# A change to a kernel

A Trainium2 kernel in Tile. Each change is traced through the code before it is run; then its result is given, and at the end why.

## The inputs

From the reference program:

~~~python
D_MODEL = 1024
BATCH = 1
SEQ = 256
DEPTH = 4
CHUNK = 64
Q_BLOCK = 128
N_MIXERS = 3
RMS_EPS = 1e-6
DA_HEADS = D_MODEL // 128
DA_HEAD_DIM = 64
DA_V_DIM = 2 * DA_HEAD_DIM
ROPE_THETA = 500000.0
ROPE_DIM = DA_HEAD_DIM // 4
CONV_KERNEL = 31
GDN_K_HEADS = D_MODEL // 128
GDN_V_HEADS = 2 * GDN_K_HEADS
GDN_HEAD_DIM = 128
GDN_CONV = 4
GDN_KEY_DIM = GDN_K_HEADS * GDN_HEAD_DIM
GDN_VAL_DIM = GDN_V_HEADS * GDN_HEAD_DIM
GDN_IN_DIM = 2 * GDN_KEY_DIM + 2 * GDN_VAL_DIM + 2 * GDN_V_HEADS
D_FF = 256 * ((8 * D_MODEL // 3 + 255) // 256)
FFN_CONV = 3
N_ATTN = (DEPTH + 2) // 3
N_CONVM = (DEPTH + 1) // 3
N_GDN = DEPTH // 3
kernel_name = "hybrid_diffattn_conformer_gdn_trunk"
~~~

The reference program's inputs, by name, type and shape:

~~~text
x: float32 [1, 256, 1024]
positions: int32 [1, 256]
norm_mix: float32 [4, 1024]
norm_ffn: float32 [4, 1024]
norm_final: float32 [1024]
attn_w_qkv: float32 [2, 1024, 3072]
attn_lambda: float32 [2, 4, 64]
attn_subln: float32 [2, 128]
attn_w_o: float32 [2, 1024, 1024]
conv_w_in: float32 [1, 1024, 2048]
conv_b_in: float32 [1, 2048]
conv_dw: float32 [1, 31, 1024]
conv_dw_b: float32 [1, 1024]
conv_ln_g: float32 [1, 1024]
conv_ln_b: float32 [1, 1024]
conv_w_out: float32 [1, 1024, 1024]
conv_b_out: float32 [1, 1024]
gdn_w_in: float32 [1, 1024, 6176]
gdn_conv: float32 [1, 4, 4096]
gdn_a_log: float32 [1, 16]
gdn_dt_bias: float32 [1, 16]
gdn_norm: float32 [1, 128]
gdn_w_o: float32 [1, 2048, 1024]
ffn_w_in: float32 [4, 1024, 5632]
ffn_dw: float32 [4, 3, 5632]
ffn_dw_b: float32 [4, 5632]
ffn_w_out: float32 [4, 2816, 1024]
~~~

## The kernel

This version passes the check below. Parts that the changes do not touch are left out, as marked.

~~~python
import math
from contextlib import ExitStack
import concourse.bass as bass
import concourse.tile as tile
from concourse import mybir
from concourse._compat import with_exitstack
F32 = mybir.dt.float32
F32R = mybir.dt.float32r
I32 = mybir.dt.int32
AF = mybir.ActivationFunctionType
ALU = mybir.AluOpType
AX = mybir.AxisListType
D = 1024
S = 256
P = 128
KC = D // P
DFF = 2816
NP_ = DFF // P
HEADS = 8
VH = 16
RMS_EPS = 1e-6
LN_EPS = 1e-5
SUB_EPS = 1e-5
L2_EPS = 1e-6
ROPE_THETA = 500000.0
DEPTH = 4
RB = 5
N_RAW = 5
PE_TAPS = 11
PE_TAPS_LAST = 12
POOL_TAPS = 5
LAG = 2
TAIL = 4
WAIT = {"ba": 2, "ba1": 2, "ba2": 1, "ba3": 1, "k0": 2, "k": 1, "q0": 2, "q": 1, "v": 2,
        "x0": 31, "xn": 2, "x": 1, "x1": 1, "t": 1, "t1": 1, "m0": 1, "m1": 1, "m2": 1, "m3": 1,
        "s0": 1, "s1": 1, "s2": 1, "s3": 1, "s4": 2, "s5": 1}
def lambda_init_fn(layer):
    return 0.8 - 0.6 * math.exp(-0.3 * layer)
class Cols:
    def __init__(self):
        self.n = 0
        self.at = {}
    def add(self, name, n):
        self.at[name] = self.n
        self.n += n
    def __getitem__(self, name):
        return self.at[name]
COLS = Cols()
# ... lines 49 to 64 left out
C_ID, C_LE, C_GT, C_ONE, C_HALF = 0, P, 2 * P, 3 * P, 3 * P + P
N_CONST = C_HALF + 16
def gdn_order():
    order = [("k", i) for i in range(8)] + [("z", i) for i in range(16)]
    order += [("v", i) for i in range(16)]
    for g in range(4):
        order += [("q", 2 * g), ("q", 2 * g + 1)]
        if g > 1:
            order += [("o", 2 * g - 4), ("o", 2 * g - 3)]
    order += [("o", i) for i in range(4, VH - TAIL)]
    return order
@with_exitstack
def trunk(ctx: ExitStack, tc: tile.TileContext, xT, pos, wst, wba, params, consts, rows, lamp, out, layers=None, mark=None):
    nc = tc.nc
    ve, ac, gp, pe = nc.vector, nc.scalar, nc.gpsimd, nc.tensor
    layers = layers or [(i, j) for i in range(DEPTH) for j in (0, 1)]
    const = ctx.enter_context(tc.tile_pool(name="const", bufs=1))
    resid = ctx.enter_context(tc.tile_pool(name="resid", bufs=1))
    wpool = ctx.enter_context(tc.tile_pool(name="wpool", bufs=1))
    small = ctx.enter_context(tc.tile_pool(name="small", bufs=2))
    wk = ctx.enter_context(tc.tile_pool(name="wk", bufs=4, space=bass.MemoryType.PSUM))
    accp = ctx.enter_context(tc.tile_pool(name="accp", bufs=1, space=bass.MemoryType.PSUM))
    def bank(name="ps"):
        return wk.tile([P, 512], F32, name=name, tag="wk")
    h = resid.tile([P, KC, S], F32, name="h")
    hsrc = xT.rearrange("(k p) t -> p k t", p=P)
    prm = const.tile([P, COLS.n], F32, name="prm")
    nsplit = COLS["conv_b_in"]
    nc.sync.dma_start(out=prm[:, :nsplit], in_=params[:, :nsplit])
    cst = const.tile([P, N_CONST], F32, name="cst")
    rw = const.tile([P, 32], F32, name="rw")
    class Stream:
        def __init__(self):
            self.done = 0
            self.raw = None
            self.units = {}
            self.total = wst.shape[0]
        def upto(self, k, parts=1):
            n = 1024 // parts
            while self.done <= min(k, self.total - 1):
                u = self.done
                src = wpool.tile([P, 1024], F32, name="wraw", tag="wraw", bufs=N_RAW)
                hi = wpool.tile([P, 1024], F32R, name="whi", tag="whi", bufs=RB)
                lo = wpool.tile([P, 1024], F32R, name="wlo", tag="wlo", bufs=RB)
                for q in range(parts):
                    nc.sync.dma_start(out=src[:, q * n:(q + 1) * n], in_=wst[u, :, q * n:(q + 1) * n])
                for q in range(parts):
                    qs = slice(q * n, (q + 1) * n)
                    ac.copy(hi[:, qs], src[:, qs])
                    ve.tensor_tensor(lo[:, qs], src[:, qs], hi[:, qs].bitcast(F32), ALU.subtract)
                self.units[u] = (hi, lo)
                self.done += 1
        def take(self, first, n=1):
            self.upto(first + RB - 1)
            got = [self.units[first + i] for i in range(n)]
            return got
    st = Stream()
    pos_unit = [0]
    def nxt(n=1):
        got = st.take(pos_unit[0], n)
        pos_unit[0] += n
        return got
    ident = cst[:, C_ID:C_ID + P]
    tri_le = cst[:, C_LE:C_LE + P]
    tri_gt = cst[:, C_GT:C_GT + P]
# ... lines 130 to 132 left out
    def col(name, i):
        c = COLS[name] + i
        return prm[:, c:c + 1]
    def bc(ap, n):
        return ap.unsqueeze(1).to_broadcast([ap.shape[0], n, ap.shape[1]])
    def bcl(ap, n):
        return ap.unsqueeze(2).to_broadcast([ap.shape[0], ap.shape[1], n])
    xh = resid.tile([P, KC, S], F32R, name="xh")
    xl = resid.tile([P, KC, S], F32R, name="xl")
    rs_bc = resid.tile([P, S], F32, name="rs_bc")
    rs_tok = resid.tile([P, 2], F32, name="rs_tok")
    state = {}
    def norm_bank(b, gname, goff):
        norm_split(b, gname, goff)
        norm_sq(b)
    def norm_split(b, gname, goff):
        for f in (2 * b, 2 * b + 1):
            g = col(gname, goff + f)
            ac.activation(xh[:, f], h[:, f], AF.Identity, scale=g)
            ve.scalar_tensor_tensor(xl[:, f], h[:, f], g, xh[:, f].bitcast(F32), ALU.mult, ALU.subtract)
    def norm_sq(b):
        hb = h[:, 2 * b:2 * b + 2]
        if b == 0:
            state["sq"] = small.tile([P, 2, S], F32, name="sqacc", tag="sqacc", bufs=1)
            state["sqs"] = [state["sq"]]
            ac.activation(state["sq"], hb, AF.Square)
        else:
            sq = small.tile([P, 2, S], F32, name="sq", tag="sq", bufs=1)
            ac.activation(sq, hb, AF.Square)
            if b == 3:
                state["sqs"].append(sq)
            else:
                ve.tensor_tensor(state["sq"], state["sq"], sq, ALU.add)
    def token_rstd(ps, eps, dst):
        t = small.tile([P, 2], F32, name="ms", tag="ms")
        ve.tensor_scalar(t, ps, eps, None, ALU.add)
        gp.tensor_tensor(dst, t, neg_half[:, 0:2], ALU.pow)
    def row_bc(src, dst=None):
        ps = bank("psr")
        for tb in range(2):
            pe.matmul(ps[:, tb * P:(tb + 1) * P], src[:, tb:tb + 1].to_broadcast([P, P]), ident, start=True, stop=True)
        if dst is None:
            return ps[:, 0:S]
        ac.copy(dst, ps[:, 0:S])
    def norm_stat():
        ps = bank("psn")
        for n, sq in enumerate(state["sqs"]):
            for tb in range(2):
                for f in range(2):
                    pe.matmul(ps[:, tb:tb + 1], sq[:, f, tb * P:(tb + 1) * P], ones_n[:, 0:1], start=(n == 0 and tb == 0 and f == 0), stop=(n == 1 and tb == 1 and f == 1))
        token_rstd(ps[:, 0:2], RMS_EPS, rs_tok)
    def split_act(pool, a, name, bufs):
        hi = pool.tile(list(a.shape), F32R, name=name + "h", tag=name + "h", bufs=bufs)
        lo = pool.tile(list(a.shape), F32R, name=name + "l", tag=name + "l", bufs=bufs)
        ac.copy(hi, a)
        ve.tensor_tensor(lo, a, hi.bitcast(F32), ALU.subtract)
        return hi, lo
    def mm3(o, w, x, start, stop):
        pe.matmul(o, w[0], x[0], start=start, stop=False)
        pe.matmul(o, w[0], x[1], start=False, stop=False)
        pe.matmul(o, w[1], x[0], start=False, stop=stop)
    def feat_proj(o, unit):
        wh, wl = (u.rearrange("p (k f) -> p k f", k=KC) for u in unit)
        for k in range(KC):
            mm3(o, (wh[:, k], wl[:, k]), (xh[:, k], xl[:, k]), k == 0, k == KC - 1)
    def pair_proj(ps, units):
        ws = [[u.rearrange("p (k f) -> p k f", k=KC) for u in unit] for unit in units]
        for k in range(KC):
            for n, (wh, wl) in enumerate(ws):
                o = ps[:, n * S:(n + 1) * S]
                pe.matmul(o, wh[:, k], xh[:, k], start=(k == 0 and n == 0), stop=False)
                pe.matmul(o, wh[:, k], xl[:, k], start=False, stop=False)
                pe.matmul(o, wl[:, k], xh[:, k], start=False, stop=(k == KC - 1 and n == 1))
    class Out:
        def __init__(self, n, bias=None):
            self.acc = [accp.tile([P, 2, S], F32, name=f"acc{b}", tag=f"acc{b}") for b in range(4)]
            self.n = n
            self.done = [0] * 4
            self.bias = bias
        def add(self, b, unit, a):
            wh, wl = (u.rearrange("p (b f) -> p b f", b=KC) for u in unit)
            i = self.done[b]
            for f in range(2):
                fb = 2 * b + f
                mm3(self.acc[b][:, f], (wh[:, fb], wl[:, fb]), a, i == 0 and f == 0, False)
            self.done[b] += 1
        def drain(self, b):
            hb = h[:, 2 * b:2 * b + 2]
            if self.bias is None:
                ve.tensor_tensor(hb, self.acc[b], hb, ALU.add)
            else:
                for f in range(2):
                    ve.scalar_tensor_tensor(h[:, 2 * b + f], self.acc[b][:, f], col(self.bias, 2 * b + f), h[:, 2 * b + f], ALU.add, ALU.add)
        def finish(self, acts, after):
            for b in range(4):
                wh, wl = (u.rearrange("p (q f) -> p q f", q=TAIL) for u in nxt()[0])
                for q, a in enumerate(acts):
                    for f in range(2):
                        fs = slice(f * P, (f + 1) * P)
                        mm3(self.acc[b][:, f], (wh[:, q, fs], wl[:, q, fs]), a, False, q == TAIL - 1 and f == 1)
                self.drain(b)
                after(b)
    def drive(main, sides, flags):
        while main:
            if all(n in flags for n in main[0][0]):
                main.pop(0)[1]()
            for sd in list(sides):
                sd[0] -= 1
                if sd[0] <= 0:
                    try:
                        sd[0] = next(sd[1])
                    except StopIteration:
                        sides.remove(sd)
    def ffn(i, after):
        with ExitStack() as es:
            pool = es.enter_context(tc.tile_pool(name=f"ffn{i}", bufs=3))
# ... lines 249 to 251 left out
            def up_proj(p):
                ps = bank("psu")
                if p == 0:
                    pair_proj(ps, nxt(2))
                    norm_stat()
                    return ps
                for gv in range(2):
                    feat_proj(ps[:, gv * S:(gv + 1) * S], nxt()[0])
                    if p == 1 and gv == 0:
                        row_bc(rs_tok, rs_bc)
                return ps
            def up_act(p, ps):
                s = pool.tile([P, 2, S], F32, name="fs")
                ve.tensor_tensor(s, ps.rearrange("p (g t) -> p g t", g=2), bc(rs_bc, 2), ALU.mult)
                y = pool.tile([P, 2, S], F32, name="fy")
                for gv in range(2):
                    c = (i * NP_ + p) * 6 + gv * 3
                    ac.activation(y[:, gv], s[:, gv], AF.Identity, scale=col("ffn_dw", c + 2), bias=col("ffn_dw_b", (i * NP_ + p) * 2 + gv))
                for j in (1, 2):
                    for gv in range(2):
                        c = (i * NP_ + p) * 6 + gv * 3
                        ve.scalar_tensor_tensor(y[:, gv, j:], s[:, gv, :S - j], col("ffn_dw", c + 2 - j), y[:, gv, j:], ALU.mult, ALU.add)
                sg = pool.tile([P, S], F32, name="fsg")
                ac.activation(sg, y[:, 0], AF.Silu)
                a = pool.tile([P, S], F32, name="fa")
                ve.tensor_tensor(a, sg, y[:, 1], ALU.mult)
                acts[p] = split_act(pool, a, "fact", 8)
            def down(p):
                u = nxt()[0]
                for b in range(4):
                    o.add(b, u, acts[p])
            for step in ffn_order():
                if step[0] == "up":
                    pss[step[1]] = up_proj(step[1])
                    if step[1] == 0:
                        continue
                    for p in ((0, 1) if step[1] == 1 else (step[1],)):
                        up_act(p, pss.pop(p))
                elif step[0] == "down":
                    down(step[1])
                else:
                    o.finish([acts[p] for p in range(step[1], NP_)], after)
    def rope_tables(rp, rope_c, rope_s):
        pos_i = rp.tile([P, S], I32, name="pos_i")
        nc.sync.dma_start(out=pos_i, in_=pos.to_broadcast([P, S]))
        ang = rp.tile([P, S], F32, name="ang")
        ve.tensor_copy(ang, pos_i)
        ve.tensor_scalar(ang, ang, col("inv", 0), None, ALU.mult)
        kk = rp.tile([P, S], F32, name="kk")
        magic = 12582912.0
        for big in (4096.0, 1.0):
# ... lines 303 to 309 left out
            ve.tensor_scalar(kk, ang, 1.0 / (2.0 * math.pi * big), magic, ALU.mult, ALU.add)
            ve.tensor_scalar(kk, kk, magic, None, ALU.subtract)
            for c in parts:
                ve.scalar_tensor_tensor(ang, kk, -c * big, ang, ALU.mult, ALU.add)
        pi = 3.1415925
        ve.tensor_scalar(ang, ang, pi, -pi, ALU.min, ALU.max)
        ve.scalar_tensor_tensor(kk, ang, -1.0, ang, ALU.mult, ALU.min)
        ve.tensor_scalar(kk, kk, math.pi / 2.0, None, ALU.add)
        ac.activation(rope_c, kk, AF.Sin)
        ac.activation(rope_s, ang, AF.Sin)
        ve.tensor_scalar(rope_s, rope_s, col("sgn", 0), None, ALU.mult)
    def attn(i, j, after):
        li = lambda_init_fn(i)
        with ExitStack() as es:
            pool = es.enter_context(tc.tile_pool(name=f"attn{i}", bufs=2))
            one = es.enter_context(tc.tile_pool(name=f"attn1{i}", bufs=1))
            cosr = one.tile([P, S], F32, name="cosr")
            sinr = one.tile([P, S], F32, name="sinr")
            rope_tables(one, cosr, sinr)
            v = one.tile([P, 2, D], F32, name="v")
            subl = one.tile([P, 1], F32, name="subl")
            ve.tensor_scalar(subl, col("subln", j), 1.0 - li, None, ALU.mult)
            lp = one.tile([P, 4, 64], F32, name="lp")
            nc.sync.dma_start(out=lp.rearrange("p a b -> p (a b)"), in_=lamp[j:j + 1].to_broadcast([P, 256]))
            lpp = one.tile([P, 2, 64], F32, name="lpp")
            lpv = lp.rearrange("p (a b) d -> p a b d", b=2)
            ve.tensor_tensor(lpp, lpv[:, :, 0], lpv[:, :, 1], ALU.mult)
            lsum = one.tile([P, 2], F32, name="lsum")
            ve.tensor_reduce(lsum, lpp, AX.X, ALU.add)
            lexp = one.tile([P, 2], F32, name="lexp")
            ac.activation(lexp, lsum, AF.Exp)
            nlam = one.tile([P, 1], F32, name="nlam")
# ... lines 342 to 346 left out
            def vproj(half, q):
                def main():
# ... lines 349 to 351 left out
                    wh, wl = (u.rearrange("p (k f) -> p k f", k=2) for u in nxt()[0])
                    for tb in range(2):
                        ts = slice(tb * P, (tb + 1) * P)
                        for k2 in range(2):
                            k = 2 * q + k2
                            mm3(pv[tb], (xh[:, k, ts], xl[:, k, ts]), (wh[:, k2], wl[:, k2]), k == 0, k == KC - 1)
                    if half == 0 and q == 2:
                        norm_stat()
                    if q == 3:
                        if half == 0:
                            row_bc(rs_tok, rs_bc)
                            ve.tensor_tensor(cosr, cosr, rs_bc, ALU.mult)
                            ve.tensor_tensor(sinr, sinr, rs_bc, ALU.mult)
                        for tb in range(2):
                            ac.activation(v[:, tb, half * 512:(half + 1) * 512], pv[tb], AF.Copy, scale=rs_tok[:, tb:tb + 1])
                        flags.add(("v", half))
                return main
            def qk(hd, z):
                def main():
# ... lines 371 to 376 left out
                    raw = pool.tile([P, 2, S], F32, name="qkraw")
                    ac.copy(raw.rearrange("p a t -> p (a t)"), ps)
                    sh = pool.tile([P, 2, S], F32, name="qksh")
                    ve.stream_shuffle(sh.rearrange("p a t -> p (a t)"), raw.rearrange("p a t -> p (a t)"), list(range(8, 16)) + list(range(8)) + list(range(16, 32)))
                    ve.tensor_tensor(sh, sh, bc(sinr, 2), ALU.mult)
                    rot = pool.tile([P, 2, S], F32, name="qkrot", bufs=3)
                    ve.tensor_tensor(rot, raw, bc(cosr, 2), ALU.mult)
                    ve.tensor_tensor(rot, rot, sh, ALU.add)
                    sides.append([3, core(hd, rot)])
                return main
            def core(hd, rot):
                def cbank(name, n):
                    if hd < HEADS // 2:
                        return accp.tile([P, 512], F32, name=name, tag=f"acc{n}")
                    return bank(name)
                def tiny(name, *shape):
                    return pool.tile([P, *shape], F32, name=name, bufs=6)
                pss = [accp.tile([P, 512], F32, name="psc", tag=f"acc{m}") for m in range(2)]
# ... lines 395 to 402 left out
                pr = pool.tile([P, 2, 2, S], F32, name="pr", bufs=5)
                for m in range(2):
                    ve.memset(pss[m][0:64].rearrange("p (a b) -> p a b", b=S)[:, :, 64:128], -1e30)
                    for qb in range(2):
                        ve.tensor_reduce(mx[:, qb, m:m + 1], pss[m][:, qb * P:(2 * qb + 1) * P], AX.X, ALU.max)
                ve.tensor_scalar(nmx, mx, -0.125, None, ALU.mult)
                for m in range(2):
                    for qb in range(2):
                        nk = (qb + 1) * P
                        ac.activation(pr[:, qb, m, 0:nk], pss[m][:, qb * P:qb * P + nk], AF.Exp, bias=nmx[:, qb, m:m + 1], scale=0.125, accum_out=sums[:, qb, m:m + 1])
                rs = tiny("rsum", 2, 2)
                ve.reciprocal(rs, sums)
                cc = tiny("cc", 2)
                ve.scalar_tensor_tensor(cc, sums[:, :, 0], nlam, rs[:, :, 1], ALU.mult, ALU.mult)
                for qb in range(2):
                    nk = (qb + 1) * P
# ... lines 419 to 423 left out
                for qb in range(2):
                    for kb in range(qb + 1):
                        n = (qb + kb) * P
                        pe.transpose(out=pt[:, n:n + P], in_=pr[:, qb, 0, kb * P:(kb + 1) * P], identity=ident)
                at = pool.tile([P, 3, P], F32, name="at")
                ac.copy(at.rearrange("p a q -> p (a q)"), pt[:, 0:384])
# ... lines 430 to 435 left out
                os = pool.tile([P, 2, P], F32, name="os")
                for qb in range(2):
                    ac.activation(os[:, qb], po[:, qb * P:(qb + 1) * P], AF.Square, scale=rs[:, qb, 0:1], accum_out=ss[:, qb:qb + 1])
                t = tiny("st", 2)
                ve.tensor_scalar(t, ss, 1.0 / P, SUB_EPS, ALU.mult, ALU.add)
                gp.tensor_tensor(t, t, neg_half[:, 0:2], ALU.pow)
                sc = tiny("sc", 2)
                ve.tensor_tensor(sc, t, rs[:, :, 0], ALU.mult)
                for qb in range(2):
                    ac.activation(os[:, qb], po[:, qb * P:(qb + 1) * P], AF.Copy, scale=sc[:, qb:qb + 1])
                yield 1
                pT = cbank("poT", 2)
                for qb in range(2):
                    pe.transpose(out=pT[:, qb * P:(qb + 1) * P], in_=os[:, qb], identity=ident)
                oh = pool.tile([P, S], F32R, name="oh", bufs=HEADS)
                ol = pool.tile([P, S], F32R, name="ol", bufs=HEADS)
                ac.activation(oh, pT[:, 0:S], AF.Identity, scale=subl)
                ve.scalar_tensor_tensor(ol, pT[:, 0:S], subl, oh.bitcast(F32), ALU.mult, ALU.subtract)
                acts[hd] = (oh, ol)
                flags.add(("o", hd))
            def down(hd):
                def main():
                    if hd == 0:
                        store["out"] = Out(HEADS)
                    u = nxt()[0]
                    for b in range(4):
                        store["out"].add(b, u, acts[hd])
                return main
            def fin():
                store["out"].finish([acts[hd] for hd in range(HEADS - TAIL, HEADS)], after)
            main = [((), vproj(0, q)) for q in range(4)]
            main += [((), qk(hd, z)) for hd in range(HEADS) for z in range(2)]
            main += [((), vproj(1, q)) for q in range(4)]
            main += [((("o", hd),), down(hd)) for hd in range(HEADS - TAIL)]
            main.append((tuple(("o", hd) for hd in range(HEADS)), fin))
            drive(main, sides, flags)
    def conformer(after):
        with ExitStack() as es:
            pool = es.enter_context(tc.tile_pool(name="cf", bufs=2))
            one = es.enter_context(tc.tile_pool(name="cf1", bufs=1))
            c = one.tile([P, KC, S], F32, name="cc")
            psum = accp.tile([P, 512], F32, name="psum", tag="acc0")
            ptok = accp.tile([P, 512], F32, name="ptok", tag="acc1")
            m0 = one.tile([P, S], F32, name="m0")
            us = {}
            sqs = {}
            def glu(b):
                ps = bank("pcu")
                if b == 0:
                    pair_proj(ps, nxt(2))
                    norm_stat()
                    us[0] = ps
                    return
                for gv in range(2):
                    feat_proj(ps[:, gv * S:(gv + 1) * S], nxt()[0])
                    if b == 1 and gv == 0:
                        row_bc(rs_tok, rs_bc)
                if b == 1:
                    glu_act(0, us.pop(0))
                glu_act(b, ps)
            def glu_act(b, ps):
                s = pool.tile([P, 2, S], F32, name="cs")
                ve.tensor_tensor(s, ps.rearrange("p (g t) -> p g t", g=2), bc(rs_bc, 2), ALU.mult)
                sg = pool.tile([P, S], F32, name="csg")
                ac.activation(sg, s[:, 1], AF.Sigmoid, bias=col("conv_b_in", KC + b))
                u = pool.tile([P, 30 + S], F32, name="cu", bufs=3)
                gp.memset(u[:, 0:30], 0.0)
                ve.scalar_tensor_tensor(u[:, 30:], s[:, 0], col("conv_b_in", b), sg, ALU.add, ALU.mult)
                us[b] = u
            def conv(b):
# ... lines 506 to 508 left out
                for n, j in enumerate(range(npe)):
                    dg = pool.tile([P, P], F32, name="dg", bufs=6)
# ... lines 511 to 517 left out
                ya, yc = (pool.tile([P, S], F32, name=f"cy{n}") for n in range(2))
                acc = accp.tile([P, 2, S], F32, name="cyp", tag=f"acc{2 + b % 2}")
                def tap(j, out, y, op=ALU.add):
                    ve.scalar_tensor_tensor(out, u[:, j:j + S], col("conv_dw", b * 31 + j), y, ALU.mult, op)
                ac.activation(ya, u[:, 30:], AF.Identity, scale=col("conv_dw", b * 31 + 30), bias=col("conv_dw_b", b))
                ac.activation(yc, u[:, 29:29 + S], AF.Copy, scale=col("conv_dw", b * 31 + 29))
                for j in range(npe, npo):
                    t = pool.tile([P, S], F32, name="ct", bufs=3)
# ... lines 526 to 540 left out
            def shift():
                pm = bank("pm0")
                pe.matmul(pm[:, 0:S], ones_n, c[:, 0], start=True, stop=True)
                ac.activation(m0, pm[:, 0:S], AF.Copy, scale=float(KC))
            def square(b):
                if b < 2:
                    ve.tensor_tensor(c[:, b], c[:, b], m0, ALU.subtract)
                sqs[b] = pool.tile([P, S], F32, name="csq", bufs=3)
                ac.activation(sqs[b], c[:, b], AF.Square)
            def stat(b):
# ... lines 551 to 557 left out
                if b == KC - 2:
                    row = one.tile([1, 512], F32, name="crow")
# ... lines 560 to 574 left out
            st4 = one.tile([P, 4], F32, name="cst4")
            mm = one.tile([P, 2], F32, name="cmm")
            tk = one.tile([P, 2], F32, name="ctk")
# ... lines 578 to 588 left out
            for b in range(KC):
                nrm = pool.tile([P, S], F32, name="cnrm")
                ve.tensor_tensor(nrm, c[:, b], pr[:, 0:S], ALU.mult)
                ve.tensor_tensor(nrm, nrm, pr[:, S:2 * S], ALU.subtract)
                a = pool.tile([P, S], F32, name="ca")
# ... lines 594 to 600 left out
    def gdn(after):
        NS = 32
        with ExitStack() as es:
            one = es.enter_context(tc.tile_pool(name="gd1", bufs=1))
            pool = es.enter_context(tc.tile_pool(name="gdw", bufs=2))
            LU = one.tile([P, NS, P], F32, name="LU")
            D0 = one.tile([P, NS, P], F32, name="D0")
            kT = one.tile([P, HEADS, S], F32, name="kT")
            v = one.tile([P, 2, VH, P], F32, name="gv")
            zs = one.tile([P, 2, VH, P], F32, name="zs")
# ... lines 611 to 614 left out
            def w2k(tag, *shape, dt=F32, src=None, bufs=2):
                n = 1
                for d in shape:
                    n *= d
                t = (src or pool).tile([P, 512], dt, name=tag, tag=tag, bufs=bufs)[:, 0:n]
                if len(shape) == 2:
                    t = t.rearrange("p (a b) -> p a b", b=shape[1])
                return t
            def tiny(name, *shape):
                return one.tile([P, *shape], F32, name=name)
            def two(x):
                return x.unsqueeze(3).to_broadcast([P, 2, x.shape[2], 2])
            def q4(ps):
                return ps.rearrange("p (a b) -> p a b", a=4)
            def flat(x):
                return x.rearrange("p a b -> p (a b)")
# ... lines 631 to 636 left out
            def ba_main():
                wb = one.tile([P, KC * 32], F32, name="wb")
# ... lines 639 to 649 left out
            def ba_chain():
# ... lines 651 to 678 left out
                for half in range(2):
                    for q in (2 * half, 2 * half + 1):
                        for c in range(2):
# ... lines 682 to 684 left out
                            ps = accp.tile([P, 512], F32, name="pE", tag=f"acc{t}")
# ... lines 686 to 689 left out
                    yield WAIT["ba3"]
            def conv(src, base, dst, act=True):
                s = w2k("wA", 2, S)
                ve.tensor_tensor(s, src, bc(rs_bc, 2), ALU.mult)
                y = w2k("wB", 2, S) if dst is None else dst
                for n in range(2):
                    ac.activation(y[:, n], s[:, n], AF.Identity, scale=col("gdn_conv", (base + n) * 4 + 3))
                for j in (1, 2, 3):
                    for n in range(2):
                        ve.scalar_tensor_tensor(y[:, n, j:], s[:, n, :S - j], col("gdn_conv", (base + n) * 4 + 3 - j), y[:, n, j:], ALU.mult, ALU.add)
                if act:
                    ac.activation(y, y, AF.Silu)
                return y
            def proj(kind, n):
                def main():
# ... lines 705 to 717 left out
                    if kind == "k":
                        dst = kT[:, n - 1:n + 1]
                        conv(ps.rearrange("p (g t) -> p g t", g=2), 8 + n - 1, dst, False)
                        sides.append([WAIT["k0"], k_post(n - 1)])
                    elif kind == "v":
                        for r in range(2):
                            ac.copy(flat(v[:, r, n - 1:n + 1]), ps[:, r * S:(r + 1) * S])
                        flags.add(("raw", n // 2))
                    else:
                        qT = store["gsc"].tile([P, 2, S], F32, name="qT", bufs=3)
# ... lines 728 to 731 left out
            def square(x):
                sq = w2k("wC", 2, S)
                ac.activation(sq, x, AF.Square)
                return sq
            def sumsq(sq, ps):
                for n in range(2):
                    for tb in range(2):
                        pe.matmul(ps[:, 2 * tb + n:2 * tb + n + 1], sq[:, n, tb * P:(tb + 1) * P], one_col, start=True, stop=True)
            def k_post(kh):
                hs = slice(kh, kh + 2)
# ... lines 742 to 749 left out
                ssk = tiny(f"ssk{kh}", 2, 2)
                ve.tensor_scalar(flat(ssk), ps, L2_EPS, None, ALU.add)
                rk = tiny(f"rk{kh}", 2, 2)
                gp.tensor_tensor(flat(rk), flat(ssk), neg_half[:, 0:4], ALU.pow)
# ... lines 754 to 762 left out
                gm = w2k("wD", 4, P)
                ve.tensor_tensor(gm, q4(ps), bc(tri_le, 4), ALU.mult)
                for n in range(2):
                    for c in range(2):
# ... lines 767 to 771 left out
            def v_chain():
                while "X0" not in flags:
                    yield 1
                pend = None
                for m in range(HEADS + 1):
                    while m < HEADS and ("raw", m) not in flags:
                        yield 1
                    if m < HEADS:
                        vT = conv(v[:, :, 2 * m:2 * m + 2].rearrange("p a b c -> p a (b c)"), 16 + 2 * m, None)
                    if pend is not None:
                        n, x = pend
                        pt = bank("pvt")
                        for tb in range(2):
                            for r in range(2):
                                pe.transpose(out=pt[:, (2 * tb + r) * P:(2 * tb + r + 1) * P], in_=x[:, r, tb * P:(tb + 1) * P], identity=ident)
                        for tb in range(2):
                            ac.activation(flat(v[:, tb, n:n + 2]), pt[:, tb * S:(tb + 1) * S], AF.Copy, scale=rinv[:, tb, n // 2:n // 2 + 1])
                        flags.add(("v", n // 4, n % 4 // 2))
                    pend = (2 * m, vT)
                    yield WAIT["v"]
            def zproj(n):
                def main():
                    gq, q = n // 4, n % 4
                    if q == 0:
                        store["z"] = [accp.tile([P, 512], F32, name="pz", tag=f"acc{2 + tb}") for tb in range(2)]
                    psz = store["z"]
                    wh, wl = (u.rearrange("p (k f) -> p k f", k=2) for u in nxt()[0])
                    for tb in range(2):
                        ts = slice(tb * P, (tb + 1) * P)
                        for k2 in range(2):
                            k = 2 * q + k2
                            mm3(psz[tb], (xh[:, k, ts], xl[:, k, ts]), (wh[:, k2], wl[:, k2]), k == 0, k == KC - 1)
                    if q == 3:
                        for tb in range(2):
                            ac.activation(flat(zs[:, tb, 4 * gq:4 * gq + 4]), psz[tb], AF.Silu, scale=rs_tok[:, tb:tb + 1])
                        flags.add(("z", gq))
                return main
            def tri_chain():
# ... lines 810 to 812 left out
                tri = es2.enter_context(tc.tile_pool(name="gtri", bufs=1))
                Ls = tri.tile([P, 32, 32], F32, name="Ls")
                X = tri.tile([P, 32, 32], F32, name="X")
                T2 = tri.tile([P, NS, 64], F32, name="T2")
# ... lines 817 to 823 left out
                for j in range(31):
                    n, m = 31 - j, j + 1
                    tmp = tri.tile([P, 512], F32, name="ltmp", tag="l2k", bufs=2)
# ... lines 827 to 842 left out
                def l1a(g16):
                    py = bank("py")
                    for s in range(2):
                        r0, r1 = 64 * s, 64 * s + 32
                        for n in range(16):
                            sy = g16 * 16 + n
                            pe.matmul(py[r1:r1 + 32, 32 * n:32 * n + 32], LU[r0:r0 + 32, sy, r1:r1 + 32], T2[r0:r0 + 32, sy, 0:32], start=True, stop=True)
                    ysb = tri.tile([P, 512], F32, name="ysb", tag="l2k", bufs=2).rearrange("p (a b) -> p a b", b=32)
                    for s in range(2):
                        r1 = 64 * s + 32
                        ac.activation(flat(ysb[r1:r1 + 32]), py[r1:r1 + 32], AF.Copy, scale=-1.0)
                    return ysb
                def l1b(g16, ysb):
# ... lines 856 to 869 left out
                def l2a(g8):
                    py = bank("py2")
                    for n in range(8):
                        sy = g8 * 8 + n
                        pe.matmul(py[64:128, 64 * n:64 * n + 64], LU[0:64, sy, 64:128], T2[0:64, sy], start=True, stop=True)
                    ysb = tri.tile([P, 512], F32, name="ysb2", tag="l2k", bufs=2).rearrange("p (a b) -> p a b", b=64)
                    ac.activation(flat(ysb[64:128]), py[64:128], AF.Copy, scale=-1.0)
                    return ysb
                def l2b(g8, ysb):
                    pu = bank("pu2")
                    for n in range(8):
                        sy = g8 * 8 + n
                        pe.matmul(pu[0:64, 64 * n:64 * n + 64], ysb[64:128, n], LU[64:128, sy, 64:128], start=True, stop=True)
                    ac.copy(LU[0:64, g8 * 8:g8 * 8 + 8, 64:128], pu[0:64].rearrange("p (a b) -> p a b", b=64))
# ... lines 884 to 900 left out
                store["gsc"] = es.enter_context(tc.tile_pool(name="gsc", bufs=2))
                flags.add("T")
            def q_post(n, qT):
# ... lines 904 to 907 left out
                ssq = tiny(f"ssq{n}", 2, 2)
                ve.tensor_scalar(flat(ssq), pss[:, 0:4], L2_EPS, None, ALU.add)
                gp.tensor_tensor(flat(ssq), flat(ssq), neg_half[:, 0:4], ALU.pow)
                rqs = tiny(f"rqs{n}", 2, 4)
                ve.tensor_scalar(rqs.rearrange(v4, r=2), two(ssq), P ** -0.5, None, ALU.mult)
                rq2 = tiny(f"rq2{n}", 2, 4)
                ve.scalar_tensor_tensor(rq2, rqs, 1.0 / P, rqs, ALU.mult, ALU.mult)
# ... lines 915 to 920 left out
                am = w2k("wD", 4, P)
                ve.tensor_tensor(am, q4(ps), bc(tri_le, 4), ALU.mult)
                for m in range(2):
                    for c in range(2):
                        s0 = c * VH + 2 * (n + m)
                        ve.tensor_tensor(D0[:, s0:s0 + 2], bc(am[:, 2 * m + c], 2), D0[:, s0:s0 + 2], ALU.mult)
                yield 1
                pkt = bank("pkt")
                for m in range(2):
                    pe.transpose(out=pkt[:, m * P:(m + 1) * P], in_=kT[:, n + m, 0:P], identity=ident)
                ac.copy(kT[:, n:n + 2, 0:P], pkt[:, 0:S].rearrange("p (a b) -> p a b", a=2))
                flags.add(("q", n // 2))
            acts = {}
            def gate(c, hg, src):
                rqs, rq2 = store["rq", hg // 4]
                ss = small.tile([P, 4], F32, name="gss", tag="gss")
                junk = w2k("wC", 4, P)
                for n in range(4):
                    ac.activation(junk[:, n], src[:, n], AF.Square, accum_out=ss[:, n:n + 1])
                t = small.tile([P, 4], F32, name="gtt", tag="gtt")
                ve.tensor_tensor(t, ss, rq2[:, c], ALU.mult)
                ve.tensor_scalar(t, t, RMS_EPS, None, ALU.add)
                gp.tensor_tensor(t, t, neg_half[:, 0:4], ALU.pow)
                sc2 = small.tile([P, 4], F32, name="gs2", tag="gs2")
                ve.tensor_tensor(sc2, t, rqs[:, c], ALU.mult)
                for n in range(4):
                    ve.scalar_tensor_tensor(zs[:, c, hg + n], src[:, n], sc2[:, n:n + 1], zs[:, c, hg + n], ALU.mult, ALU.mult)
            def scan(i):
                hg = 4 * i
# ... lines 950 to 955 left out
                for n in range(4):
                    pe.matmul(pv[:, n * P:(n + 1) * P], LU[:, hg + n], v[:, 0, hg + n], start=True, stop=True)
                vn = w2k("wE", 4, P, src=sc_, bufs=3)
                ve.tensor_tensor(vn, q4(pv), bcl(sj[:, 0, hs], P), ALU.mult)
                vne = w2k("wC", 4, P)
                for n in range(4):
                    ac.activation(vne[:, n], vn[:, n], AF.Copy, scale=eg[:, 1, 0, hg + n:hg + n + 1])
                yield WAIT["s0"]
                pS = bank("pS")
# ... lines 965 to 979 left out
                for m in range(2):
                    pe.matmul(pq[:, m * S:(m + 1) * S], qT[:, m, P:S], flat(St[:, 2 * m:2 * m + 2]), start=True, stop=True)
                qS = w2k("wE", 4, P, src=sc_, bufs=3)
                for n in range(4):
                    ac.activation(qS[:, n], pq[:, n * P:(n + 1) * P], AF.Copy, scale=eg[:, 0, 1, hg + n:hg + n + 1])
                yield WAIT["s2"]
                flags.add(("s", i))
                pv = bank("pv1")
                for n in range(4):
                    pe.matmul(pv[:, n * P:(n + 1) * P], LU[:, VH + hg + n], v[:, 1, hg + n], start=True, stop=True)
                vn = w2k("wE", 4, P, src=sc_, bufs=3)
                ve.tensor_tensor(vn, q4(pv), bcl(sj[:, 1, hs], P), ALU.mult)
                yield WAIT["s3"]
# ... lines 993 to 998 left out
                for m in range(2):
# ... lines 1000 to 1002 left out
                    for r in range(2):
                        for tb in range(2):
                            pe.transpose(out=pt[:, (2 * r + tb) * P:(2 * r + tb + 1) * P], in_=zs[:, tb, hg + 2 * m + r], identity=ident)
                    oh = sc_.tile([P, 2, S], F32R, name="goh", bufs=2)
                    ol = sc_.tile([P, 2, S], F32R, name="gol", bufs=2)
                    pt3 = pt.rearrange("p (a b) -> p a b", a=2)
                    gcol = col("gdn_norm", 0)
                    ac.activation(oh, pt3, AF.Identity, scale=gcol)
                    ve.scalar_tensor_tensor(ol, pt3, gcol, oh.bitcast(F32), ALU.mult, ALU.subtract)
                    for r in range(2):
                        acts[hg + 2 * m + r] = (oh[:, r], ol[:, r])
                    flags.add(("o", i, m))
                    yield WAIT["s5"]
            def down(n):
                def main():
                    if "out" not in store:
                        store["out"] = Out(VH)
                    u = nxt()[0]
                    for b in range(4):
                        store["out"].add(b, u, acts[n])
                    flags.add(("d", n))
                return main
            def fin():
                store["out"].finish([acts[n] for n in range(VH - TAIL, VH)], after)
            main = []
            steps = {"k": proj, "v": proj, "q": proj, "z": zproj, "o": down}
            needs = {"q": lambda n: ("T",), "o": lambda n: (("o", n // 4, n % 4 // 2),)}
            for kind, n in gdn_order():
                step = steps[kind](kind, n) if steps[kind] is proj else steps[kind](n)
                main.append((needs[kind](n) if kind in needs else (), step))
            main.append(((("o", 3, 1),), fin))
            sides += [[1, tri_chain()], [1, v_chain()]] + [[1, scan(i)] for i in range(4)]
            drive(main, sides, flags)
    def names(k):
        if k >= len(layers):
            return "norm_final", 0
        i, s = layers[k]
        return ("norm_ffn" if s else "norm_mix"), i * KC
    def after_of(k):
        nm, off = names(k + 1)
        def last(b):
            norm_sq(b)
            for f in (2 * b, 2 * b + 1):
                ac.activation(h[:, f], h[:, f], AF.Identity, scale=col(nm, f))
        return last if k + 1 == len(layers) else lambda b: norm_bank(b, nm, off)
    warm = small.tile([P, P], F32, name="warm", tag="warm", bufs=1)
    ve.memset(warm, 0.0)
    ac.copy(small.tile([P, 1], F32, name="warm1", tag="warm1", bufs=1), warm[:, 0:1])
    ps = bank("psw")
    for n in range(3):
        pe.matmul(ps.rearrange("p (a b) -> p a b", a=4), warm, bc(warm, 4), start=True, stop=True)
    nm, off = names(0)
    for b in range(4):
        nc.sync.dma_start(out=h[:, 2 * b:2 * b + 2], in_=hsrc[:, 2 * b:2 * b + 2])
        norm_split(b, nm, off)
        st.upto(b, 2 if b == 0 else 1)
        norm_sq(b)
    nc.sync.dma_start(out=cst, in_=consts)
    st.upto(4)
    nc.sync.dma_start(out=rw, in_=rows.to_broadcast([P, 32]))
    nc.sync.dma_start(out=prm[:, nsplit:], in_=params[:, nsplit:])
    for k, (i, s) in enumerate(layers):
        if mark:
            mark(nc, (i, s))
        if s:
            ffn(i, after_of(k))
        elif i % 3 == 0:
            attn(i, i // 3, after_of(k))
        elif i % 3 == 1:
            conformer(after_of(k))
        else:
            gdn(after_of(k))
    norm_stat()
    rs = row_bc(rs_tok)
    od = out.rearrange("(k p) t -> p k t", p=P)
    for b in range(4):
        hb = h[:, 2 * b:2 * b + 2]
        ve.tensor_tensor(hb, hb, bc(rs, 2), ALU.mult)
        nc.sync.dma_start(out=od[:, 2 * b:2 * b + 2], in_=hb)
def ffn_order():
    order = []
    last = NP_ - TAIL
    for p in range(NP_):
        order.append(("up", p))
        c = (p - 1 - LAG) // 2
        if p % 2 == 1 and c >= 0 and p < NP_ - 3:
            order += [("down", 2 * c), ("down", 2 * c + 1)]
    done = sum(1 for o in order if o[0] == "down")
    order += [("down", p) for p in range(done, last)]
    order.append(("finish", last))
    return order
def pack(inp, layers=None):
    import numpy as np
    layers = layers or [(i, j) for i in range(DEPTH) for j in (0, 1)]
    a = {k: np.asarray(v) for k, v in inp.items()}
    units = []
    def feat(w):
        return w.reshape(KC, P, P).transpose(1, 0, 2).reshape(P, 1024)
    def tok(w):
        return w.reshape(2, P, 512).transpose(1, 0, 2).reshape(P, 1024)
    def outs(w):
        n = w.shape[0] // P
        tail = w[(n - TAIL) * P:].reshape(TAIL, P, 4, 256).transpose(2, 1, 0, 3).reshape(4, P, 1024)
        return [w[b * P:(b + 1) * P] for b in range(n - TAIL)] + list(tail)
    for i, s in layers:
        if s:
            wi, wo = a["ffn_w_in"][i], outs(a["ffn_w_out"][i])
            for step in ffn_order():
                if step[0] == "up":
                    p = step[1]
                    for gv in range(2):
                        c = gv * DFF + p * P
                        units.append(feat(wi[:, c:c + P]))
                elif step[0] == "down":
                    units.append(wo[step[1]])
                else:
                    units += wo[step[1]:]
        elif i % 3 == 0:
            w, wo = a["attn_w_qkv"][i // 3], a["attn_w_o"][i // 3]
            def vhalf(half):
                return [tok(w[q * 256:(q + 1) * 256, 2048 + half * 512:2048 + (half + 1) * 512]) for q in range(4)]
# ... lines 1124 to 1130 left out
        elif i % 3 == 1:
# ... lines 1132 to 1136 left out
            units += outs(wo)
        else:
            w, wo = a["gdn_w_in"][i // 3], a["gdn_w_o"][i // 3]
            wo = outs(wo)
            for kind, n in gdn_order():
                if kind == "o":
                    units.append(wo[n])
                elif kind == "z":
                    c = 4096 + (n // 4) * 512
                    q = n % 4
                    units.append(tok(w[q * 256:(q + 1) * 256, c:c + 512]))
                else:
                    c = {"q": 0, "k": 1024, "v": 2048}[kind] + n * P
                    units.append(feat(w[:, c:c + P]))
            units += wo[VH - TAIL:]
    wst = np.stack(units)
    wba = a["gdn_w_in"][0][:, 6144:6176].reshape(KC, P, 32).transpose(1, 0, 2).reshape(P, KC * 32)
    prm = np.zeros((P, COLS.n), np.float32)
    def put(name, x):
        x = x.reshape(-1, P)
        prm[:, COLS[name]:COLS[name] + x.shape[0]] = x.T
    put("norm_mix", a["norm_mix"])
# ... lines 1159 to 1162 left out
    put("conv_b_in", a["conv_b_in"][0])
    put("conv_dw", a["conv_dw"][0].reshape(31, KC, P).transpose(1, 0, 2))
    put("conv_dw_b", a["conv_dw_b"][0])
    put("conv_ln_g", a["conv_ln_g"][0])
    put("conv_ln_b", a["conv_ln_b"][0])
    put("conv_b_out", a["conv_b_out"][0])
    put("gdn_conv", a["gdn_conv"][0].reshape(4, 32, P).transpose(1, 0, 2))
    put("ffn_dw", a["ffn_dw"].reshape(DEPTH, 3, 2, NP_, P).transpose(0, 3, 2, 1, 4))
    put("ffn_dw_b", a["ffn_dw_b"].reshape(DEPTH, 2, NP_, P).transpose(0, 2, 1, 3))
    half = 8
    inv = np.power(np.float32(ROPE_THETA), -np.arange(half, dtype=np.float32) * np.float32(2.0) / np.float32(16))
    d = np.arange(P) % 64
    prm[:, COLS["inv"]] = np.where(d < 16, inv[d % 8], 0.0)
    prm[:, COLS["sgn"]] = np.where(d < 8, -1.0, 1.0)
    cst = np.zeros((P, N_CONST), np.float32)
    r = np.arange(P)
    cst[:, C_ID:C_ID + P] = np.eye(P)
    cst[:, C_LE:C_LE + P] = r[:, None] <= r[None, :]
    cst[:, C_GT:C_GT + P] = r[:, None] > r[None, :]
    cst[:, C_ONE:C_ONE + P] = 1.0 / D
    cst[:, C_HALF:] = -0.5
    rows = np.concatenate([a["gdn_dt_bias"], a["gdn_a_log"]], axis=1)
    return {
        "xT": np.ascontiguousarray(a["x"][0].T),
        "pos": a["positions"].reshape(1, S),
        "wst": wst,
        "wba": np.ascontiguousarray(wba),
        "params": prm,
        "consts": cst,
        "rows": np.ascontiguousarray(rows),
        "lamp": np.ascontiguousarray(a["attn_lambda"].reshape(2, 256)),
    }
def kernel(**inputs):
    import numpy as np
    import concourse.bacc as bacc
    from concourse.bass_utils import run_bass_kernel_spmd
    arrays = pack(inputs)
    nc = bacc.Bacc("TRN2", target_bir_lowering=False, num_devices=1)
    aps = {k: nc.dram_tensor(k, v.shape, mybir.dt.from_np(v.dtype), kind="ExternalInput").ap() for k, v in arrays.items()}
    out = nc.dram_tensor("out", (D, S), F32, kind="ExternalOutput").ap()
    with tile.TileContext(nc) as tc:
        trunk(tc, **aps, out=out)
    r = run_bass_kernel_spmd(nc, [arrays], core_ids=[0])
    return np.ascontiguousarray(r.results[0]["out"].T).reshape(1, S, D)
~~~

## The check

Each version is built for the chip and then run in the instruction-level simulator with its race detector on. The run must end, and the outputs must be finite and agree with the reference within bounds. A version can fail by a data race, a semaphore race, a deadlock, NaN or inf, wrong values, a read of memory that it has not written, or a refusal by the build. The simulator fills memory that was never written with NaN and refuses most reads of bytes that still belong to an earlier tile. Tile gives a tile its slot at its first write; tiles of one tag take their slots in the order in which the code first writes them, while other ready work may be reordered; a deadlock over slots is found when the kernel is built.

## Change 1, to the kernel above

~~~diff
--- before.py
+++ after.py
@@ -167,15 +167,13 @@
         t = small.tile([P, 2], F32, name="ms", tag="ms")
         ve.tensor_scalar(t, ps, eps, None, ALU.add)
         gp.tensor_tensor(dst, t, neg_half[:, 0:2], ALU.pow)
-    def row_bc(src, dst=None):
+    def row_bc(src, dst):
         ps = bank("psr")
         for tb in range(2):
             pe.matmul(ps[:, tb * P:(tb + 1) * P], src[:, tb:tb + 1].to_broadcast([P, P]), ident, start=True, stop=True)
-        if dst is None:
-            return ps[:, 0:S]
         ac.copy(dst, ps[:, 0:S])
-    def norm_stat():
-        ps = bank("psn")
+    def norm_stat(ps=None):
+        ps = bank("psn") if ps is None else ps
         for n, sq in enumerate(state["sqs"]):
             for tb in range(2):
                 for f in range(2):
@@ -1038,12 +1036,20 @@
             return "norm_final", 0
         i, s = layers[k]
         return ("norm_ffn" if s else "norm_mix"), i * KC
+    def to_rows(b):
+        for tb in range(2):
+            for f in (2 * b, 2 * b + 1):
+                pe.transpose(out=state["rows"][tb][b // 2][:, f % 4 * P:(f % 4 + 1) * P], in_=h[:, f, tb * P:(tb + 1) * P], identity=ident)
     def after_of(k):
         nm, off = names(k + 1)
         def last(b):
             norm_sq(b)
             for f in (2 * b, 2 * b + 1):
                 ac.activation(h[:, f], h[:, f], AF.Identity, scale=col(nm, f))
+            if b == 0:
+                state["rows"] = [[bank("prow") for _ in range(2)] for _ in range(2)]
+            else:
+                to_rows(b - 1)
         return last if k + 1 == len(layers) else lambda b: norm_bank(b, nm, off)
     warm = small.tile([P, P], F32, name="warm", tag="warm", bufs=1)
     ve.memset(warm, 0.0)
@@ -1072,13 +1078,18 @@
             conformer(after_of(k))
         else:
             gdn(after_of(k))
-    norm_stat()
-    rs = row_bc(rs_tok)
-    od = out.rearrange("(k p) t -> p k t", p=P)
-    for b in range(4):
-        hb = h[:, 2 * b:2 * b + 2]
-        ve.tensor_tensor(hb, hb, bc(rs, 2), ALU.mult)
-        nc.sync.dma_start(out=od[:, 2 * b:2 * b + 2], in_=hb)
+    norm_stat(accp.tile([P, 512], F32, name="psn", tag="acc0"))
+    to_rows(3)
+    od = out.rearrange("(a p) d -> p a d", p=P)
+    with tc.tile_pool(name="fin", bufs=4) as fp:
+        for n in range(2):
+            for tb in range(2):
+                y = fp.tile([P, 512], F32, name="fo")
+                if tb == 0:
+                    ac.activation(y, state["rows"][tb][n], AF.Copy, scale=rs_tok[:, tb:tb + 1])
+                else:
+                    ve.tensor_scalar(y, state["rows"][tb][n], rs_tok[:, tb:tb + 1], None, ALU.mult)
+                nc.sync.dma_start(out=od[:, tb, n * 512:(n + 1) * 512], in_=y)
 def ffn_order():
     order = []
     last = NP_ - TAIL
@@ -1199,8 +1210,8 @@
     arrays = pack(inputs)
     nc = bacc.Bacc("TRN2", target_bir_lowering=False, num_devices=1)
     aps = {k: nc.dram_tensor(k, v.shape, mybir.dt.from_np(v.dtype), kind="ExternalInput").ap() for k, v in arrays.items()}
-    out = nc.dram_tensor("out", (D, S), F32, kind="ExternalOutput").ap()
+    out = nc.dram_tensor("out", (S, D), F32, kind="ExternalOutput").ap()
     with tile.TileContext(nc) as tc:
         trunk(tc, **aps, out=out)
     r = run_bass_kernel_spmd(nc, [arrays], core_ids=[0])
-    return np.ascontiguousarray(r.results[0]["out"].T).reshape(1, S, D)
+    return r.results[0]["out"].reshape(1, S, D)
~~~

### Trace

**Step 1. The hunks in order.**
- `row_bc(src, dst)` loses its `None` default and its PSUM return.
- `norm_stat(ps=None)` takes an optional PSUM tile. Without one it still calls `bank("psn")`.
- New `to_rows(b)` issues four fp32 PE transposes of `h[:, f, ...]` into `state["rows"][tb][b // 2]`.
- `last(b)` allocates four `prow` tiles (tag `wk`) at b = 0 and calls `to_rows(b - 1)` at b = 1, 2, 3.
- The epilogue uses a `psn` tile on tag `acc0`, `to_rows(3)`, a pool `fin` of 4 × [128, 512] fp32, four scalings and four DMAs.
- `out` becomes (S, D), and the host transpose goes.

**Step 2. Callers of `row_bc`.** The printed calls in `up_proj`, `vproj` and `glu` all read `row_bc(rs_tok, rs_bc)`. The only printed call without a destination was `rs = row_bc(rs_tok)`, which the diff removes. Calls inside left-out lines (`ba_main`, parts of conformer) cannot be judged here. For the remaining calls the body is unaltered.

**Step 3. When `last` runs.** `after_of(k)` returns `last` only for `k + 1 == len(layers)`, which is layer (3, 1), an `ffn`. Its `finish` does, per b: `nxt()`, 24 matmuls into `acc[b]`, `self.drain(b)`, `after(b)`. The trips are:
- b = 0: `sqacc` is written, h[0], h[1] are scaled by `norm_final`, and `prow` tiles are named with no write yet.
- b = 1: h[2], h[3] are scaled, then `to_rows(0)`.
- b = 2: then `to_rows(1)`.
- b = 3: then `to_rows(2)`.
- After the layer: `norm_stat`, then `to_rows(3)`.

Each transpose therefore follows, in code, the ACT write of the h slice it reads. Tile records the read-after-write and inserts the wait. The squares precede the in-place scaling, so the statistic sees unscaled h, and the ACT write carries its dependency on the square's read.

**Step 4. Are the transposed positions right, and is every column written?** `to_rows(0)`: f = 0, 1 go to `rows[tb][0]` columns 0:128 and 128:256. `to_rows(1)`: f = 2, 3 go to columns 256:384 and 384:512 of the same tile. `to_rows(2)`: f = 4, 5 give `f % 4` = 0, 1 in `rows[tb][1]`. `to_rows(3)`: f = 6, 7 fill 256:512. The input is [128 features, 128 tokens], so the output is [tokens, features]. Every 512-column tile is completely written for both tb, so no NaN columns or old tile's bytes remain under the later full-tile reads.

**Step 5. Do four transposes in one bank harm each other?** Each overwrites its own 128 columns, and nothing accumulates in a `prow` bank. The Trainium skill's PSUM page states that a first-matmul flag clears bits and leaves data, and that four 128×128 transposes packed into one bank are fine because nothing accumulates. Each output is 128 × 4 = 512 bytes per partition, inside the 2 KiB bank. Input, identity and output are all fp32. Closed.

**Step 6. Can the `wk` slots deadlock?** There are 4 slots, and four `prow` tiles stay live together until the epilogue. First writes are in the order `rows[0][0]`, `rows[1][0]` (at b = 1), then `rows[0][1]`, `rows[1][1]` (at b = 3). Earlier users are the `psu` tiles. Every "up" step precedes the finish in `ffn_order`, and `up_act(p, pss.pop(p))` reads each with `bc(rs_bc, 2)`, depending only on earlier work. They release without needing anything later. Does any `wk` tile come after the four? The parameterless `norm_stat()` would have been a fifth, written before `to_rows(3)` and blocked by tiles not yet read. The epilogue instead passes `accp.tile(..., tag="acc0")`. `row_bc` is no longer called there. Exactly four slots serve four tiles, so no cycle forms.

**Step 7. The `acc0` slot.** `accp` has one buffer per tag. Its earlier holder is the layer's `Out.acc[0]`, last read by `drain(0)` on VectorE, code-earlier and independent of `psn`. Tile waits for that release. `norm_stat` writes columns 0:2 with `start` on the first matmul only. The second column finds cleared bits and overwrites, and later ones add. `token_rstd` reads only `ps[:, 0:2]`. The bank is separate from all `prow` banks: 4 + 4 = 8 banks, the same total as before.

**Step 8. PE order against the weight ring.** At b = 1 the PE stream has the matmuls of unit b, then transposes waiting on ACT's scaling of h[0], h[1]. Could ACT be stuck behind a weight copy needing those transposes? `ac.copy(hi...)` waits only for matmuls of a unit five back, which are earlier in the PE stream. At the tail, `upto` is bounded by `self.total - 1`. No edge points from an earlier instruction to a later one.

**Step 9. Epilogue operands.** ACT reads a PSUM fp32 tile with `scale=rs_tok[:, tb:tb + 1]`, a [128, 1] pointer. VectorE does `tensor_scalar` with one PSUM tensor and an SBUF pointer scalar. Both write fp32 SBUF. GpSimd and DMA touch no PSUM here. `rs_tok[p, tb]` holds token tb·128 + p, because `norm_stat` puts tokens on output partitions, matching the rows of `rows[tb]`. It is written by `gp.tensor_tensor` before either reader in code, a cross-engine edge Tile tracks.

**Step 10. Bank conflicts at the end.** ACT reads `rows[0][n]`, VectorE reads `rows[1][n]`: different banks. PE may still run `to_rows(3)` into `rows[tb][1]` while `rows[tb][0]` is read, also different banks. Reads of `rows[tb][1]` depend on those transposes in the same tile. Closed by the tile dependency.

**Step 11. Space and output.** `fin` takes 4 × 2 KiB = 8 KiB per partition after the `ffn` pool has closed. That pool's printed tiles alone hold 18 KiB plus 16 KiB for `fact`, so there is no growth at the peak. Four `fo` tiles fit four buffers. `out.rearrange("(a p) d -> p a d", p=P)` on (256, 1024) gives [128, 2, 1024]. The four slices [128, 512] cover it once each. The host `reshape(1, S, D)` matches.

**Step 12. Weighing.** No fault followed from any step. The riskiest new access is the four live `prow` tiles filling the whole `wk` tag while the final statistic still needs a bank. `norm_stat(accp.tile([P, 512], F32, name="psn", tag="acc0"))` closes it. The remaining doubt is an unseen `row_bc` call without a destination. The forecast is a pass.

Verdict before the run: it passes the check (chance of passing: 93 in 100).

### Result

The version passed the check.

## Why change 1 passed

A near version deadlocked:

~~~text
DeadlockException: Deadlock detected!
Tile psn_17567 (needed by I-17568, InstMatmult from kernel.py::180) is waiting for a slot of tag 'wk' of pool 'wk' (bufs=4); all of that tag's slots are held by prow_17461, prow_17462, prow_17463, prow_17464.
If the tiles on a line above must be live at the same time, raise bufs= for their tag or give some of them another tag.
  line 1214, in kernel: with tile.TileContext(nc) as tc:
~~~

From that version to this one:

~~~diff
--- before.py
+++ after.py
@@ -173,6 +173,6 @@
             pe.matmul(ps[:, tb * P:(tb + 1) * P], src[:, tb:tb + 1].to_broadcast([P, P]), ident, start=True, stop=True)
         ac.copy(dst, ps[:, 0:S])
-    def norm_stat():
-        ps = bank("psn")
+    def norm_stat(ps=None):
+        ps = bank("psn") if ps is None else ps
         for n, sq in enumerate(state["sqs"]):
             for tb in range(2):
@@ -1079,5 +1079,5 @@
         else:
             gdn(after_of(k))
-    norm_stat()
+    norm_stat(accp.tile([P, 512], F32, name="psn", tag="acc0"))
     to_rows(3)
     od = out.rearrange("(a p) d -> p a d", p=P)
~~~

The riskiest point is the `wk` tag. The pool's `bufs=4` gives it four slots, and `last` names four `prow` tiles through `bank`. The transposes for b = 0 and 2 first write two each, so all four are held once `to_rows(2)` has run. They are released only after the epilogue reads, and those reads scale by `rs_tok`, which `norm_stat` produces.

The near version has `norm_stat()`, whose `ps = bank("psn")` asks for a fifth `wk` slot. Its message shows the cycle: `psn_17567`, needed by I-17568, waits for tag 'wk' (bufs=4) while `prow_17461` to `prow_17464` hold every slot. Those tiles wait for readers that need the statistic. The rule comes from the message and the code: when all of a tag's slots are held, a tile cannot take one until a holder is released.

This version passes `accp.tile([P, 512], F32, name="psn", tag="acc0")`. The last holder of `acc0` is the output accumulator of the final `ffn`, read for the last time by `drain(0)`, which needs nothing from the epilogue. The statistic can therefore run, and `to_rows(3)` and the four reads follow. The tag already existed, so the count stays at four `wk` banks plus four `acc` banks, the eight that the Trainium skill's page on PSUM gives per partition.

On a chip. No chip run of this version is shown, and a pass in the simulator leaves that open.

The trace in hindsight. The forecast was right, and by the real cause. Step 6 decided it, naming the would-be fifth `wk` tile; step 7 closed `acc0`.

Step 8 is false in "`ac.copy(hi...)` waits only for matmuls of a unit five back". The copy also waits for the DMA into `src`, and its slot for the VectorE subtract that read the old `hi`. Its conclusion stands: with `RB` = 5, `upto` has loaded every unit by the first `nxt()` of the last `finish`.

Step 6 is false in "Earlier users are the `psu` tiles": the layer's own `psn` and `psr` also come from `bank`. They too are released without needing later work.

Step 2 left open a call of `row_bc` without a destination in left-out lines; the clean build settles that for the simulator's run.

To carry over. When a change keeps several tiles of one tag live across later code, count that tag's slots and look for any later tile of the same tag that their readers depend on; if they hold every slot before its first write, the build deadlocks, and possible cures are another slot in that tag, one from a tag whose last holder is released without it, or a first write earlier in the code, before they hold every slot.
